# A change to a kernel

A Trainium2 kernel in Tile for eight cores. Each change is traced through the code before it is run; then its result is given, and at the end why.

## The inputs

From the reference program:

~~~python
D_MODEL = 1024
BATCH = 1
SEQ = 512
DEPTH = 2
POOL_WIDTH = D_MODEL // 4
FOURIER_WIDTH = D_MODEL // 4
ATTN_WIDTH = D_MODEL // 2
POOL_WINDOWS = (2, 4, 8, 16)
N_POOL_GROUPS = len(POOL_WINDOWS)
POOL_GROUP_DIM = POOL_WIDTH // N_POOL_GROUPS
N_FOURIER_GROUPS = 4
FOURIER_GROUP_DIM = FOURIER_WIDTH // N_FOURIER_GROUPS
ATTN_HEADS = 4
ATTN_HEAD_DIM = ATTN_WIDTH // (2 * ATTN_HEADS)
ATTN_V_DIM = 2 * ATTN_HEAD_DIM
Q_BLOCK = 128
D_FF = 2816
IN_COLS = POOL_WIDTH + FOURIER_WIDTH + 3 * ATTN_WIDTH
NORM_EPS = 1e-6
kernel_name = "hybrid_pool_fourier_diffattn_macaron_encoder"
_drawn_inputs = setup_float32
def setup_float32(seed: int = 0) -> dict:
    key = jax.random.key(0)
    ks = jax.random.split(key, 24)
    f32 = jnp.float32
    def nrm(k, shape, fan_in):
        return jax.random.normal(k, shape, f32) * (fan_in ** -0.5)
    def gain(k, shape):
        return 1.0 + 0.05 * jax.random.normal(k, shape, f32)
    return {
        "x": jax.random.normal(ks[0], (BATCH, SEQ, D_MODEL), f32),
        "ffn1_norm": gain(ks[1], (DEPTH, D_MODEL)),
        "ffn1_w_gate": nrm(ks[2], (DEPTH, D_MODEL, D_FF), D_MODEL),
        "ffn1_w_up": nrm(ks[3], (DEPTH, D_MODEL, D_FF), D_MODEL),
        "ffn1_w_down": nrm(ks[4], (DEPTH, D_FF, D_MODEL), D_FF),
        "mix_norm": gain(ks[5], (DEPTH, D_MODEL)),
        "w_in": nrm(ks[6], (DEPTH, D_MODEL, IN_COLS), D_MODEL),
        "pool_w": nrm(ks[7], (DEPTH, N_POOL_GROUPS, POOL_GROUP_DIM, POOL_GROUP_DIM), POOL_GROUP_DIM),
        "pool_scale": gain(ks[8], (DEPTH, POOL_WIDTH)),
        "fourier_w": nrm(ks[9], (DEPTH, FOURIER_WIDTH, FOURIER_WIDTH), FOURIER_WIDTH),
        "lam_q1": 0.1 * jax.random.normal(ks[10], (DEPTH, ATTN_HEAD_DIM), f32),
        "lam_k1": 0.1 * jax.random.normal(ks[11], (DEPTH, ATTN_HEAD_DIM), f32),
        "lam_q2": 0.1 * jax.random.normal(ks[12], (DEPTH, ATTN_HEAD_DIM), f32),
        "lam_k2": 0.1 * jax.random.normal(ks[13], (DEPTH, ATTN_HEAD_DIM), f32),
        "attn_head_norm": gain(ks[14], (DEPTH, ATTN_WIDTH)),
        "w_out": nrm(ks[15], (DEPTH, D_MODEL, D_MODEL), D_MODEL),
        "ffn2_norm": gain(ks[16], (DEPTH, D_MODEL)),
        "ffn2_w_gate": nrm(ks[17], (DEPTH, D_MODEL, D_FF), D_MODEL),
        "ffn2_w_up": nrm(ks[18], (DEPTH, D_MODEL, D_FF), D_MODEL),
        "ffn2_w_down": nrm(ks[19], (DEPTH, D_FF, D_MODEL), D_FF),
        "final_norm": gain(ks[20], (D_MODEL,)),
    }
def setup_float32(seed=0):
    import zlib
    import numpy as np
    out = dict(_drawn_inputs(seed))
    spreads = {}
    factors = {'lam_k1': 2.683}
    for name, (base, spread) in spreads.items():
        noise = np.random.default_rng([zlib.crc32(name.encode()), seed]).standard_normal(out[name].shape)
        drawn = base * np.exp(spread * noise) if base else spread * noise
        out[name] = __import__('jax').numpy.asarray(drawn.astype(out[name].dtype))
    for name, factor in factors.items():
        out[name] = (out[name] * factor).astype(out[name].dtype)
    return out
def setup_inputs():
    return {k: jnp.asarray(v).astype(jnp.bfloat16) for k, v in setup_float32(0).items()}
~~~

## The kernel

This version passes the check below. Parts that the changes do not touch are left out, as marked.

~~~python
import math
import ml_dtypes
import numpy as np
import concourse.bass as bass
from concourse import mybir
F32 = mybir.dt.float32
BF = mybir.dt.bfloat16
I32 = mybir.dt.int32
AF = mybir.ActivationFunctionType
OP = mybir.AluOpType
ET = mybir.EngineType
GROUPS = [list(range(8))]
EPS = 1e-6
WINDOWS = (2, 4, 8, 16)
SLOPES = [2.0 ** (-8.0 * (i + 1) / 4) for i in range(4)]
def input_shard_spec():
    s = ("core_a", "core_b", "hbm")
    return {
        "ffn1_w_gate": (None, None, s),
        "ffn1_w_up": (None, None, s),
        "ffn1_w_down": (None, s, None),
        "ffn2_w_gate": (None, None, s),
        "ffn2_w_up": (None, None, s),
        "ffn2_w_down": (None, s, None),
    }
def _bf(a):
    return np.ascontiguousarray(a).astype(ml_dtypes.bfloat16)
def _tables():
    p = np.arange(128)
    eye = np.eye(128)
    ident = _bf(np.concatenate([eye, 0.5 * eye, np.ones((128, 128))], axis=1))
    s = np.arange(512)
    ang = 2 * np.pi * ((s[:, None] * s[None, :]) % 512) / 512
    cs = np.stack([np.cos(ang), -np.sin(ang)], 0) / math.sqrt(512)
    dft = _bf(cs.reshape(2, 4, 128, 512).transpose(2, 0, 1, 3).reshape(128, 4096))
    pool = np.zeros((4, 512, 512))
    for g, w in enumerate(WINDOWS):
        left = w // 2
        right = w - 1 - left
        for t in range(512):
            lo, hi = max(t - left, 0), min(t + right + 1, 512)
            pool[g, lo:hi, t] += 1.0 / (hi - lo)
            pool[g, t, t] -= 1.0
    band = np.zeros((4, 128, 4, 144))
    for k in range(4):
        c0, c1 = max(0, 128 * k - 8), min(512, 128 * k + 136)
        band[:, :, k, : c1 - c0] = pool[:, 128 * k : 128 * k + 128, c0:c1]
    pool = _bf(band.reshape(512, 576))
    c = np.arange(64)
    a2 = 2 * np.pi * ((c[:, None] * c[None, :]) % 64) / 64
    cc, sc = np.cos(a2) / 8.0, np.sin(a2) / 8.0
    csm = np.zeros((2, 64, 64))
    for b in range(2):
        csm[b, :, 0:32] = cc[:, 32 * b : 32 * b + 32]
        csm[b, :, 32:64] = sc[:, 32 * b : 32 * b + 32]
    csm = _bf(csm.reshape(128, 64))
    y = np.arange(1024) - 384
    win = -np.abs(p[:, None] - y[None, :]).astype(np.float32)
    bias = np.concatenate([win * sl for sl in SLOPES], axis=0).astype(np.float32)
    lam = np.zeros((2, 258), np.float32)
    for l in range(2):
        lam[l, l * 128 : (l + 1) * 128] = -1.0
        lam[l, 256] = 0.8 - 0.6 * math.exp(-0.3 * l)
        lam[l, 257] = 1.0
    return ident, dft, pool, csm, bias, lam
def kernel(tc, ins, outs):
    nc = tc.nc
    PE, ACT, DVE, SP = nc.tensor, nc.scalar, nc.vector, nc.sync
    t_id, t_dft, t_pool, t_csm, t_bias, t_lam = [
        nc.inline_tensor(a, name=n)
        for a, n in zip(_tables(), ("c_id", "c_dft", "c_pool", "c_csm", "c_bias", "c_lam"))
    ]
    rank = SP.partition_id()
    arank = ACT.partition_id()
    head, qh = rank // 2, rank % 2
    ahead, aqh = arank // 2, arank % 2
    import contextlib
    with contextlib.ExitStack() as st:
        cpool = st.enter_context(tc.sbuf_pool(name="const", bufs=1))
        wpool = st.enter_context(tc.sbuf_pool(name="work", bufs=2))
        psum = st.enter_context(tc.psum_pool(name="psum", bufs=1))
        st.enter_context(tc.manual_schedule(engines={ET.PE, ET.Activation, ET.DVE, ET.Pool, ET.SP}))
        def big(shape, dt=F32):
            return psum.tile(shape, dt, name="big", tag="big", bufs=4)
        def aux(shape, dt=F32):
            return psum.tile(shape, dt, name="aux", tag="aux", bufs=1)
        def ssum(shape, dt=F32):
            return psum.tile(shape, dt, name="ss", tag="ss", bufs=1)
        def gated(dma, on):
            if on is not None:
                tc.add_manual_dep(
                    dma.ins, on.ins.name,
                    mybir.DependencyInfo(mybir.DependencyClass.Sync, mybir.DependencyReason.DATA),
                    reason="pace",
                )
        x2 = ins["x"][0] if len(ins["x"].shape) == 3 else ins["x"]
        xo = cpool.tile([32, 2, 1024], BF, name="xo")
        ident = cpool.tile([128, 384], BF, name="ident")
        rows0 = cpool.tile([8, 128], BF, name="rows0")
        rows = cpool.tile([60, 128], BF, name="rows")
        dum = cpool.tile([1, 2], F32, name="dum")
        DVE.memset(dum[:], 0.0)
        def warm_table(func):
            ACT.activation(dum[:, 1:2], dum[:, 0:1], func)
        ACT.dma_start(out=ident[:], in_=t_id[:, :])
        SP.dma_start(out=xo[:, 0, :], in_=x2[bass.ds(rank * 32, 32), :])
        ACT.dma_start(out=rows0[:], in_=ins["ffn1_norm"][0].rearrange("(k p) -> k p", p=128))
        SP.dma_start(out=xo[:, 1, :], in_=x2[bass.ds(rank * 32 + 256, 32), :])
        nc.gpsimd.memset(rows[:], 0.0)
        warm_table(AF.Silu)
        I1 = ident[:, 0:128]
        I05 = ident[:, 128:256]
        ONES = ident[:, 256:384]
        def load_rows():
            for i, nm in enumerate(("ffn1_norm", "mix_norm", "ffn2_norm")):
                nc.gpsimd.dma_start(out=rows[i * 16 : i * 16 + 16, :], in_=ins[nm][:, :].rearrange("l (k p) -> (l k) p", p=128))
            nc.gpsimd.dma_start(out=rows[48:56, :], in_=ins["final_norm"][:].rearrange("(k p) -> k p", p=128))
        def load_rows2(on):
            gated(SP.dma_start(out=rows[56:58, :], in_=ins["attn_head_norm"][:, bass.ds(head * 128, 128)]), on)
            gated(SP.dma_start(out=rows[58:60, 0:64], in_=ins["pool_scale"][:, bass.ds(head * 64, 64)]), on)
        wg, wu, wd = {}, {}, {}
        def ffn_loads(l, f):
            wg[l, f] = cpool.tile([128, 8, 352], BF, name=f"wg{l}{f}", tag=f"wg{f}")
            wu[l, f] = cpool.tile([128, 8, 352], BF, name=f"wu{l}{f}", tag=f"wu{f}")
            wd[l, f] = cpool.tile([128, 3, 1024], BF, name=f"wd{l}{f}", tag=f"wd{f}")
            g = ins[f"ffn{f}_w_gate"][l].rearrange("(k p) c -> p k c", p=128)
            u = ins[f"ffn{f}_w_up"][l].rearrange("(k p) c -> p k c", p=128)
            d = ins[f"ffn{f}_w_down"][l]
            out = []
            for k in (0, 4):
                out.append(lambda on, k=k: gated(SP.dma_start(out=wg[l, f][:, k : k + 4, :], in_=g[:, k : k + 4, :]), on))
                out.append(lambda on, k=k: gated(SP.dma_start(out=wu[l, f][:, k : k + 4, :], in_=u[:, k : k + 4, :]), on))
            out.append(lambda on: gated(SP.dma_start(out=wd[l, f][:, 0:2, :], in_=d[0:256, :].rearrange("(k p) c -> p k c", p=128)), on))
            out.append(lambda on: gated(SP.dma_start(out=wd[l, f][0:96, 2, :], in_=d[256:352, :]), on))
            return out
        first = ffn_loads(0, 1)
        for fn in first[:2]:
            fn(None)
        win, woa, wop, wof, fw, pw = {}, {}, {}, {}, {}, {}
        def mix_alloc(l):
            win[l] = cpool.tile([128, 8, 448], BF, name=f"win{l}", tag="win")
            woa[l] = cpool.tile([128, 1024], BF, name=f"woa{l}", tag="woa")
            wop[l] = cpool.tile([64, 1024], BF, name=f"wop{l}", tag="wop")
            wof[l] = cpool.tile([128, 2, 1024], BF, name=f"wof{l}", tag="wof")
            fw[l] = cpool.tile([64, 256], BF, name=f"fw{l}", tag="fw")
            pw[l] = cpool.tile([32, 64], BF, name=f"pw{l}", tag="pw")
        def mix_loads(l):
            mix_alloc(l)
            W = ins["w_in"][l].rearrange("(k p) c -> p k c", p=128)
            WO = ins["w_out"][l]
            out = []
            for o, base, n, mul in ((128, 1024, 128, head), (0, 512, 128, head), (256, 1536, 128, head)):
                out.append(lambda on, o=o, base=base, n=n, mul=mul: gated(
                    SP.dma_start(out=win[l][:, :, o : o + n], in_=W[:, :, bass.ds(mul * n + base, n)]), on))
            def small(on):
                gated(SP.dma_start(out=win[l][:, :, 384:416], in_=W[:, :, bass.ds(rank * 32, 32)]), on)
                gated(SP.dma_start(out=win[l][:, :, 416:448], in_=W[:, :, bass.ds(rank * 32 + 256, 32)]), on)
            out.append(small)
            def wo(on):
                gated(SP.dma_start(out=fw[l][:], in_=ins["fourier_w"][l][bass.ds(head * 64, 64), :]), on)
                gated(SP.dma_start(out=pw[l][:], in_=ins["pool_w"][l].rearrange("g c d -> (g c) d")[bass.ds(rank * 32, 32), :]), on)
                gated(SP.dma_start(out=wof[l][:], in_=WO[256:512, :].rearrange("(k p) c -> p k c", p=128)), on)
            out.append(wo)
            def wo2(on):
                gated(SP.dma_start(out=wop[l][:], in_=WO[bass.ds(head * 64, 64), :]), on)
                gated(SP.dma_start(out=woa[l][:], in_=WO[bass.ds(head * 128 + 512, 128), :]), on)
            out.append(wo2)
            return out
        dft = cpool.tile([128, 2, 4, 512], BF, name="dft")
        pmat = cpool.tile([128, 4, 144], BF, name="pmat")
        csm = cpool.tile([64, 64], BF, name="csm")
        bias = cpool.tile([128, 2, 512], F32, name="bias")
        def ld_small(on):
            gated(SP.dma_start(out=csm[:], in_=t_csm[bass.ds(qh * 64, 64), :]), on)
        def ld_bias(on):
            for h in range(2):
                gated(SP.dma_start(out=bias[:, h, :], in_=t_bias[bass.ds(head * 128, 128), bass.ds((384 - 256 * h) - qh * 128, 512)]), on)
        def ld_dft(on, i):
            gated(SP.dma_start(out=dft[:, i], in_=t_dft[:, i * 2048 : (i + 1) * 2048].rearrange("p (k t) -> p k t", k=4)), on)
        def ld_pool(on):
            gated(SP.dma_start(out=pmat[:], in_=t_pool[bass.ds(head * 128, 128), :].rearrange("p (k t) -> p k t", k=4)), on)
        res = [psum.tile([128, 8, 32], F32, name=f"res{h}", bufs=1) for h in range(2)]
        gcol0 = cpool.tile([128, 8], F32, name="gcol0")
        for h in range(2):
            if h == 1:
                tp0 = ssum([128, 8], BF)
                PE.transpose(tp0[:], rows0[:], I1[0:8, 0:8])
                DVE.tensor_copy(gcol0[:], tp0[:])
            for d in range(8):
                PE.matmul(res[h][:, d, :], xo[:, h, d * 128 : (d + 1) * 128], I1[0:32, 0:32],
                          start=(d == 0), stop=(d == 7), skip_group_check=True)
        gcol = cpool.tile([128, 60], F32, name="gcol")
        def gains():
            tp = aux([128, 60], BF)
            PE.transpose(tp[:], rows[:], I1[0:60, 0:60])
            DVE.tensor_copy(gcol[:], tp[:])
            DVE.tensor_scalar(out=gcol[:, 48:56], in0=tp[:, 48:56], scalar1=0.375, scalar2=None, op0=OP.mult)
        hT = [cpool.tile([128, 8, 8, 32], BF, name=f"hT{h}") for h in range(2)]
        recv = [cpool.tile([128, 8, 256], BF, name=f"recv{h}") for h in range(2)]
        send = [cpool.tile([128, 8, 8, 32], BF, name=f"send{h}") for h in range(2)]
        class Block:
            def __init__(self, outs_):
                self.outs = outs_
                self.cm = tc.collective(replica_groups=GROUPS, shared_outs=outs_, sems=len(outs_))
                self.cc = self.cm.__enter__()
                self.left = len(outs_)
            def fire(self, i, in_ap, **kw):
                sem = self.cc.sems[i]
                inc = self.cc.remote_dma_broadcast_einops(self.outs[i], in_ap, remote_sem=sem, **kw)
                self.cc.wait_inc(sem, inc, acquire=[self.outs[i]])
                self.left -= 1
                if self.left == 0:
                    self.cm.__exit__(None, None, None)
        def keep_warm(n, dst=None):
            t = big([128, 512]) if dst is None else dst
            for _ in range(n):
                PE.matmul(t[:, 0:256], ONES, ident[:, 0:256], start=True, stop=True, skip_group_check=True)
        def flat(t):
            return t.rearrange("p a b c -> p a (b c)")
        def flat4(t):
            return t.rearrange("p a b c -> p (a b c)")
        hTq = [flat4(hT[h][:]).rearrange("p (q r k i) -> p q r k i", q=2, r=8, k=8) for h in range(2)]
        sendq = [[flat4(send[h][:])[:, q * 1024 : (q + 1) * 1024].rearrange("p (s d i) -> p s d i", s=8, d=8) for q in range(2)] for h in range(2)]
        recvq = [[recv[h][:].rearrange("p a b -> p (a b)")[:, q * 1024 : (q + 1) * 1024].rearrange("p (r f) -> p r f", r=8) for q in range(2)] for h in range(2)]
        A2A = dict(rearrange="R p S f -> S p R f")
        AG = dict(repeat="R p f -> S p R f")
        state = {}
        def open_chain(h):
            state["blk"] = Block([recv[h][:], flat(hT[h][:])])
        def fire_a2a(h, i=0):
            state["blk"].fire(i, flat(send[h][:]), **A2A)
        def reduce_in(h, scale_ap):
            def go():
                for r in range(8):
                    PE.matmul(res[h][:].rearrange("p a b -> p (a b)"), scale_ap, recv[h][:, r, :],
                              start=False, stop=(r == 7), skip_group_check=True)
            return go
        def reduce_pre(h, scale_ap):
            box = {}
            def add():
                box["t"] = wpool.tile([128, 4, 256], BF, name="radd", bufs=1)
                DVE.tensor_tensor(out=box["t"][:], in0=recv[h][:, 0:4, :], in1=recv[h][:, 4:8, :], op=OP.add)
            def go():
                for r in range(4):
                    PE.matmul(res[h][:].rearrange("p a b -> p (a b)"), scale_ap, box["t"][:, r, :],
                              start=False, stop=(r == 3), skip_group_check=True)
            return add, go
        def reduce_q(h, q, scale_ap):
            for r in range(8):
                mm = PE.matmul(res[h][:, :, q * 16 : q * 16 + 16], scale_ap, recvq[h][q][:, r, :],
                               start=False, stop=(r == 7), skip_group_check=True)
            return mm
        def rsqrt_steps(src, scale, n, eps=EPS, parts=128, ready=False):
            t = wpool.tile([128, 5, n], F32, name=f"rq{n}")
            v, y, a, b, r = (t[:parts, i] for i in range(5))
            steps = []
            if ready:
                v = src
            else:
                steps.append(lambda: DVE.tensor_scalar(out=v, in0=src, scalar1=scale, scalar2=eps, op0=OP.mult, op1=OP.add))
            steps.append(lambda: DVE.tensor_scalar(out=y.bitcast(I32), in0=v.bitcast(I32), scalar1=-0.5, scalar2=float(0x5F3759DF), op0=OP.mult, op1=OP.add))
            if n == 1:
                steps.append(lambda: DVE.tensor_scalar(out=a, in0=y, scalar1=y, scalar2=v, op0=OP.mult, op1=OP.mult))
            else:
                steps.append(lambda: DVE.tensor_tensor(out=b, in0=y, in1=y, op=OP.mult))
                steps.append(lambda: DVE.tensor_tensor(out=a, in0=b, in1=v, op=OP.mult))
            steps.append(lambda: DVE.scalar_tensor_tensor(out=b, in0=a, scalar=-10.0 / 3.0, in1=a, op0=OP.add, op1=OP.mult))
            steps.append(lambda: DVE.scalar_tensor_tensor(out=r, in0=b, scalar=5.0, in1=y, op0=OP.add, op1=OP.mult))
            return steps, r
        def rsqrt(src, scale, shape, **kw):
            steps, r = rsqrt_steps(src, scale, shape[1], **kw)
            for fn in steps:
                fn()
            return r
        rb = cpool.tile([128, 256], F32, name="rb")
        rbv = rb[:].rearrange("p (r i) -> p r i", r=8)
        def norm_pieces(h, gc, gt=None, idx=1):
            box = {}
            def p1():
                xg = wpool.tile([128, 8, 32], F32, name="xg")
                sq = wpool.tile([128, 8, 32], BF, name="sq")
                ACT.activation(sq[:], res[h][:], AF.Square)
                DVE.tensor_tensor(out=xg[:], in0=res[h][:], in1=(gt or gcol)[:, gc : gc + 8].unsqueeze(2).to_broadcast([128, 8, 32]), op=OP.mult)
                box.update(sq=sq, xg=xg)
            def p2():
                ss = ssum([128, 32])
                for d in range(8):
                    PE.matmul(ss[:], ONES, box["sq"][:, d, :], start=(d == 0), stop=(d == 7))
                rs = rsqrt(ss[:], 1.0 / 1024, [128, 32])
                hh = wpool.tile([128, 8, 32], BF, name="hh")
                DVE.scalar_tensor_tensor(out=hh[:], in0=box["xg"][:], scalar=0.375, in1=rs.unsqueeze(1).to_broadcast([128, 8, 32]), op0=OP.mult, op1=OP.mult)
                state["blk"].fire(idx, hh[:].rearrange("p a b -> p (a b)"), **AG)
            return p1, p2, box
        def gain16(gc):
            return gcol[:, gc : gc + 8].unsqueeze(2).to_broadcast([128, 8, 16])
        def norm_q(h, q, gc, idx):
            box = {}
            r_ = res[h][:, :, q * 16 : q * 16 + 16]
            def p1():
                box["xg"] = wpool.tile([128, 8, 16], F32, name="xg16")
                box["sq"] = wpool.tile([128, 8, 16], BF, name="sq16")
                ACT.activation(box["sq"][:], r_, AF.Square)
                DVE.tensor_tensor(out=box["xg"][:], in0=r_, in1=gain16(gc), op=OP.mult)
            def sums():
                ss = ssum([128, 16])
                for d in range(8):
                    PE.matmul(ss[:], ONES, box["sq"][:, d, :], start=(d == 0), stop=(d == 7))
                steps, rs = rsqrt_steps(ss[:], 1.0 / 1024, 16)
                def last_step():
                    hh = wpool.tile([128, 8, 16], BF, name="hh16")
                    DVE.scalar_tensor_tensor(out=hh[:], in0=box["xg"][:], scalar=0.375, in1=rs.unsqueeze(1).to_broadcast([128, 8, 16]), op0=OP.mult, op1=OP.mult)
                    state["blk"].fire(idx, hh[:].rearrange("p a b -> p (a b)"), **AG)
                return steps + [last_step]
            return p1, sums
        def late_q(h, gc, idx):
            box = {}
            def p1(q):
                xg = wpool.tile([128, 8, 16], BF, name="xgb16")
                DVE.tensor_tensor(out=xg[:], in0=res[h][:, :, q * 16 : q * 16 + 16], in1=gain16(gc), op=OP.mult)
                state["blk"].fire(idx + q, xg[:].rearrange("p a b -> p (a b)"), **AG)
                if q == 1:
                    box["sq"] = wpool.tile([128, 8, 32], BF, name="sq")
                    ACT.activation(box["sq"][:], res[h][:], AF.Square)
            def p2():
                ss = aux([128, 32])
                for d in range(8):
                    PE.matmul(ss[:], ONES, box["sq"][:, d, :], start=(d == 0), stop=(d == 7))
                rs = rsqrt(ss[:], 1.0 / 1024, [128, 32])
                state["blk"].fire(idx + 2, rs, **AG)
            return p1, p2
        def late_norm(h, gc, gt=None, idx=0):
            box = {}
            def p1():
                xg = wpool.tile([128, 8, 32], BF, name="xgb")
                sq = wpool.tile([128, 8, 32], BF, name="sq")
                box["xg"] = DVE.tensor_tensor(out=xg[:], in0=res[h][:], in1=(gt or gcol)[:, gc : gc + 8].unsqueeze(2).to_broadcast([128, 8, 32]), op=OP.mult)
                state["blk"].fire(idx, xg[:].rearrange("p a b -> p (a b)"), **AG)
                ACT.activation(sq[:], res[h][:], AF.Square)
                box["sq"] = sq
            def p2():
                ss = ssum([128, 32])
                for d in range(8):
                    PE.matmul(ss[:], ONES, box["sq"][:, d, :], start=(d == 0), stop=(d == 7))
                rs = rsqrt(ss[:], 1.0 / 1024, [128, 32])
                state["blk"].fire(idx + 1, rs, **AG)
            return p1, p2, box
        ev = {"n": 0}
        def evac(out, in_):
            ev["n"] += 1
            if ev["n"] % 2:
                return DVE.tensor_copy(out, in_)
            return ACT.activation(out, in_, AF.Copy)
        state["blk"] = Block([flat(hT[0][:]), rbv, flat(hT[1][:])])
        p1, p2, box = late_norm(0, 0, gt=gcol0)
        p1()
        p2()
        for fn in first[2:4]:
            fn(box["xg"])
        p1, p2, _ = norm_pieces(1, 0, gt=gcol0, idx=2)
        p1()
        p2()
        keep_warm(5)
        load_rows()
        for fn in first[4:]:
            fn(box["xg"])
        last = {"mm": None}
        def MM(*a, **k):
            last["mm"] = PE.matmul(*a, **k)
            return last["mm"]
        ffn_act = {}
        def ffn_units(l, f, h, late=False, qin=False, qout=False):
            units = []
            act = wpool.tile([128, 3, 256], BF, name="act")
            ffn_act[0] = act
            rhs = (lambda k: hTq[h].rearrange("p q r k i -> p r q k i")[:, :, :, k, :]) if qin else (lambda k: hT[h][:, :, k, :])
            def gate(ft):
                M = 128 if ft < 2 else 96
                box = {}
                def part(which, k0):
                    def go():
                        if "pg" not in box:
                            box["pg"] = big([128, 2, 256])
                        w = (wg if which == 0 else wu)[l, f]
                        for k in range(k0, k0 + 4):
                            MM(box["pg"][:M, which, :], w[:, k, ft * 128 : ft * 128 + M], rhs(k),
                               start=(k == 0 and (which == 0 or not late)), stop=(k == 7), skip_group_check=True)
                        if which == 1 and k0 == 4:
                            sil = wpool.tile([128, 256], BF, name="sil")
                            if late:
                                gu = wpool.tile([128, 2, 256], F32, name="gu")
                                for i in range(2):
                                    DVE.scalar_tensor_tensor(out=gu[:M, i], in0=box["pg"][:M, i, :], scalar=0.375, in1=rb[:M], op0=OP.mult, op1=OP.mult)
                                g_, u_ = gu[:M, 0], gu[:M, 1]
                            else:
                                g_, u_ = box["pg"][:M, 0, :], box["pg"][:M, 1, :]
                            ACT.activation(sil[:M], g_, AF.Silu)
                            DVE.tensor_tensor(out=act[:M, ft, :], in0=sil[:M], in1=u_, op=OP.mult)
                    return go
                if late and ft == 0:
# ... lines 400 to 402 left out
            def down(j, fts):
                def go():
                    if j not in pos:
                        pos[j] = (aux if j == 0 else big)([128, 2, 256])
                    po = pos[j]
                    for i in range(2):
                        d = 2 * j + i
                        for ft in fts:
                            K = 128 if ft < 2 else 96
                            MM(po[:, i, :], wd[l, f][:K, ft, d * 128 : (d + 1) * 128], act[:K, ft, :],
                               start=(ft == 0 and i == 0), stop=(ft == 2 and i == 1), skip_group_check=True)
                    if 2 not in fts:
                        return
                    dst = send[h][:, :, 2 * j : 2 * j + 2, :].rearrange("p s d i -> p d s i")
                    src = po[:].rearrange("p d (s i) -> p d s i", s=8)
                    evac(dst, src)
                return go
            def down_q(q, jj, fts):
                def go():
                    if (q, jj) not in pos:
                        pos[q, jj] = (aux if (q, jj) == (0, 0) else big)([128, 4, 128])
                    pt = pos[q, jj]
                    for i in range(4):
                        d = 4 * jj + i
                        for ft in fts:
                            K = 128 if ft < 2 else 96
                            MM(pt[:, i, :], wd[l, f][:K, ft, d * 128 : (d + 1) * 128],
                               act[:K, ft, :].rearrange("p (s i) -> p s i", s=8)[:, :, q * 16 : q * 16 + 16],
                               start=(ft == 0 and i == 0), stop=(ft == 2 and i == 3), skip_group_check=True)
                    if 2 in fts:
                        evac(sendq[h][q][:, :, 4 * jj : 4 * jj + 4, :].rearrange("p s d i -> p d s i"), pt[:].rearrange("p d (s i) -> p d s i", s=8))
                        if jj == 1:
                            state["blk"].fire(q, flat(sendq[h][q]), **A2A)
                return go
            for ft in range(3):
# ... lines 438 to 445 left out
        def run(units, inserts):
            for i, u in enumerate(units):
                for fn in inserts.get(i, ()):
                    fn()
                u()
            for i in sorted(inserts):
                if i >= len(units):
                    for fn in inserts[i]:
                        fn()
        def paced(loads, positions, inserts):
            for fn, p in zip(loads, positions):
                inserts.setdefault(p, []).append(lambda fn=fn: fn(last["mm"]))
        def chain_inserts(h, sc, gc, at=(5, 7, 9), idx=1):
            p1, p2, _ = norm_pieces(h, gc, idx=idx)
            add, red = reduce_pre(h, sc)
            return {at[0]: [add], at[1]: [red, p1], at[2]: [p2]}
        lamt = cpool.tile([2, 258], F32, name="lamt")
        lv = cpool.tile([2, 4, 64], BF, name="lv")
        nlam = [cpool.tile([128, 1], F32, name=f"nlam{l}") for l in range(2)]
        w2 = [cpool.tile([96, 1024], BF, name=f"w2{l}") for l in range(2)]
        hns = cpool.tile([128, 2], F32, name="hns")
        def lam_setup():
            ACT.dma_start(out=lamt[:], in_=t_lam[:, :])
            for i, nm in enumerate(("lam_q1", "lam_k1", "lam_q2", "lam_k2")):
                ACT.dma_start(out=lv[:, i, :], in_=ins[nm][:, :])
        lsum = cpool.tile([2, 4], F32, name="lsum")
        def lam_exp():
            for i in range(2):
                lp = wpool.tile([2, 64], F32, name="lp")
                DVE.tensor_tensor(out=lp[:], in0=lv[:, 2 * i, :], in1=lv[:, 2 * i + 1, :], op=OP.mult)
                DVE.tensor_reduce(out=lsum[:, i : i + 1], in_=lp[:], axis=mybir.AxisListType.X, op=OP.add)
            ACT.activation(lsum[:, 2:4], lsum[:, 0:2], AF.Exp)
        def lam_fin():
            DVE.tensor_tensor(out=lsum[:, 0:1], in0=lsum[:, 2:3], in1=lsum[:, 3:4], op=OP.subtract)
            DVE.tensor_tensor(out=lsum[:, 1:2], in0=lsum[:, 0:1], in1=lamt[:, 256:257], op=OP.add)
            for l in range(2):
                lam_init = 0.8 - 0.6 * math.exp(-0.3 * l)
                DVE.tensor_scalar(out=hns[:, l : l + 1], in0=gcol[:, 56 + l : 57 + l], scalar1=0.375 * (1.0 - lam_init), scalar2=None, op0=OP.mult)
        def lam_spread():
            for l in range(2):
                pl = big([128, 1])
                PE.matmul(pl[:], lamt[:, l * 128 : (l + 1) * 128], lsum[:, 1:2], start=True, stop=True)
                DVE.tensor_copy(nlam[l][:], pl[:])
        pts = cpool.tile([64, 32], BF, name="pts")
        mts = cpool.tile([128, 2, 64], BF, name="mts")
        def prep_a(l):
            pt = big([64, 32], BF)
            PE.transpose(pt[:], pw[l][:], I1[0:32, 0:32])
            mt = big([128, 2, 64])
            for k in range(2):
                PE.matmul(mt[:, k, :], fw[l][:, k * 128 : (k + 1) * 128], csm[:], start=True, stop=True)
            DVE.tensor_scalar(out=pts[:], in0=pt[:], scalar1=gcol[0:64, 58 + l : 59 + l], scalar2=None, op0=OP.mult)
            DVE.tensor_copy(mts[:], mt[:])
        def prep_b(l, ns):
            for n in ns:
                pg = big([96, 512])
                for k in range(2):
                    PE.matmul(pg[0:64, :], mts[:, k, :], wof[l][:, k, n * 512 : (n + 1) * 512], start=(k == 0), stop=(k == 1))
                PE.matmul(pg[64:96, :], pts[:], wop[l][:, n * 512 : (n + 1) * 512], start=True, stop=True)
                ACT.activation(w2[l][:, n * 512 : (n + 1) * 512], pg[:], AF.Copy)
        kT = cpool.tile([128, 512], BF, name="kT")
        qT = cpool.tile([128, 2, 128], BF, name="qT")
        vu = cpool.tile([128, 4, 192], BF, name="vu")
        zT = cpool.tile([96, 512], BF, name="zT")
        oT = [cpool.tile([128, 128], BF, name=f"oT{h}") for h in range(2)]
        ppid = PE.partition_id()
        def mixer(l, early=()):
# ... lines 513 to 515 left out
            def win_k(h):
                pk = big([128, 256])
                for k in range(8):
                    MM(pk[:], win[l][:, k, 128:256], hT[h][:, :, k, :], start=(k == 0), stop=(k == 7))
                ACT.activation(kT[:, h * 256 : (h + 1) * 256], pk[:], AF.Copy)
            def win_kq(q):
                if q == 0:
                    zb["k"] = big([128, 256])
                pk = zb["k"]
                for k in range(8):
                    MM(pk[:, q * 128 : q * 128 + 128], win[l][:, k, 128:256], hTq[1][:, q, :, k, :], start=(q == 0 and k == 0), stop=(q == 1 and k == 7), skip_group_check=True)
                if q == 1:
                    ACT.activation(kT[:, 256:512].rearrange("p (r q i) -> p q r i", r=8, q=2), pk[:].rearrange("p (q r i) -> p q r i", q=2, r=8), AF.Copy)
            def win_c(h):
                hc = wpool.tile([128, 8, 256], BF, name="hc")
                DVE.tensor_copy(hc[:].rearrange("p k (r i) -> p k r i", r=8), hT[h][:].rearrange("p r k i -> p k r i"))
                hcs[h] = hc
            def win_cq(q):
                if q == 0:
                    hcs[1] = wpool.tile([128, 8, 256], BF, name="hc")
                DVE.tensor_copy(hcs[1][:].rearrange("p k (r q i) -> p k r q i", r=8, q=2)[:, :, :, q, :], hTq[1][:, q].rearrange("p r k i -> p k r i"))
            def win_q(h):
                pq = big([128, 128])
                for k in range(8):
                    if h == 0:
                        rhs = hT[0][:, bass.ds((ppid % 2) * 4, 4), k, :]
                    else:
                        rhs = hTq[1].rearrange("p q r k i -> p r q k i")[:, bass.ds((ppid % 2) * 4, 4), :, k, :]
                    MM(pq[:], win[l][:, k, 0:128], rhs, start=(k == 0), stop=(k == 7))
                ACT.activation(qT[:, h, :], pq[:], AF.Copy, scale=0.125)
            def win_v(h, t, ks=range(8)):
                if t == 0 and ks[0] == 0:
                    zb["v", h] = (ssum if h else big)([128, 2, 192])
                pv = zb["v", h]
                for k in ks:
                    MM(pv[:, t, :], hcs[h][:, k, t * 128 : t * 128 + 128], win[l][:, k, 256:448], start=(k == 0), stop=(k == 7), skip_group_check=True)
            def evac_v(h):
                DVE.tensor_copy(vu[:, 2 * h : 2 * h + 2, :], zb["v", h][:])
            def four(t0, t1, copy=True):
                if "z" not in zb:
                    zb["z"] = aux([96, 512])
# ... lines 557 to 564 left out
            def score(h):
                for j in range(2):
                    s = big([128, 512])
                    MM(s[:], qT[64 * j : 64 * j + 64, h, :], kT[64 * j : 64 * j + 64, :], start=True, stop=True)
                    S[h, j] = s
            def smax(h, j):
                if j == 0:
                    st_[h] = wpool.tile([128, 8], F32, name="stt")
                stt = st_[h]
                sb = wpool.tile([128, 512], F32, name=f"sb{j}")
                DVE.tensor_tensor_reduce(out=sb[:], in0=S[h, j][:], in1=bias[:, h, :], scale=-1.0, scalar=3.0e38,
                                         op0=OP.add, op1=OP.min, accum_out=stt[:, j : j + 1])
                pr[h, j, "sb"] = sb
            def sexp(h, j):
                stt = st_[h]
                sb = pr[h, j, "sb"]
                p = wpool.tile([128, 512], BF, name=f"p{j}")
                ACT.activation(p[:], sb[:], AF.Exp, bias=stt[:, j : j + 1], scale=-1.0, accum_out=stt[:, 2 + j : 3 + j])
                pr[h, j] = p
            def pre_coef(h):
                stt = st_[h]
                return [
                    lambda: DVE.tensor_scalar(out=stt[:, 6:7], in0=stt[:, 2:3], scalar1=nlam[l][:], scalar2=None, op0=OP.mult),
                    lambda: DVE.tensor_scalar(out=stt[:, 7:8], in0=stt[:, 2:3], scalar1=stt[:, 2:3], scalar2=EPS, op0=OP.mult, op1=OP.mult),
                ]
            def coef(h):
                stt = st_[h]
                cd = wpool.tile([128, 128], BF, name="cd")
                pr[h, "d"] = cd
                return [
                    lambda: DVE.reciprocal(stt[:, 4:5], stt[:, 3:4]),
                    lambda: DVE.tensor_scalar(out=cd[:], in0=I1, scalar1=stt[:, 6:7], scalar2=stt[:, 4:5], op0=OP.mult, op1=OP.mult),
                ]
            def ptr(h, j):
                if j == 0:
                    pr[h, "t"] = (aux if h else big)([128, 4, 128])
                for t in range(4):
                    MM(pr[h, "t"][:, t, :], pr[h, j][:, t * 128 : (t + 1) * 128], I1 if j == 0 else pr[h, "d"][:],
                       start=(j == 0 and t == 0), stop=(j == 1 and t == 3), skip_group_check=True)
            def pcopy(h):
                pT = wpool.tile([128, 4, 128], BF, name="pT")
                ACT.activation(pT[:], pr[h, "t"][:], AF.Copy)
                pr[h, "T"] = pT
            def pv(h):
                if h == 0:
                    pr["o"] = ssum([128, 4, 128])
                o = pr["o"][:, h, :]
                for t in range(4):
                    MM(o, pr[h, "T"][:, t, :], vu[:, t, 0:128], start=(t == 0), stop=(t == 3), skip_group_check=True)
            def osq(h):
                sq = wpool.tile([128, 128], F32, name="osq")
                pr[h, "ss"] = wpool.tile([128, 1], F32, name="oss")
                ACT.activation(sq[:], pr["o"][:, h, :], AF.Square, accum_out=pr[h, "ss"][:])
            def onorm(h, fill=(), hold=False):
                stt = st_[h]
                v = wpool.tile([128, 1], F32, name="ov")
                DVE.tensor_scalar(out=v[:], in0=pr[h, "ss"][:], scalar1=1.0 / 128, scalar2=stt[:, 7:8], op0=OP.mult, op1=OP.add)
                steps, rr = rsqrt_steps(v[:], None, 1, ready=True)
                on = wpool.tile([128, 128], BF, name="on")
# ... lines 624 to 632 left out
            def osel(h):
                ot = pr["o"][:, 2 + h, :]
                MM(ot, pr[h, "n"][:], I1, start=True, stop=True, skip_group_check=True)
                ACT.activation(oT[h][:], ot, AF.Copy)
            po = {}
            def wout_lin(h, js):
                for j in js:
                    po[h, j] = big([128, 2, 256])
                    for i in range(2):
                        d = 2 * j + i
                        MM(po[h, j][:, i, :], w2[l][:, d * 128 : (d + 1) * 128], zT[:, h * 256 : (h + 1) * 256],
                           start=(i == 0), stop=False, skip_group_check=True)
            def wout_att(h, js):
                for j in js:
                    for i in range(2):
                        d = 2 * j + i
                        MM(po[h, j][:, i, bass.ds((ppid % 2) * 128, 128)], woa[l][:, d * 128 : (d + 1) * 128], oT[h][:], start=False, stop=(i == 1), skip_group_check=True)
                    (DVE.tensor_copy if j == 3 else ACT.copy)(send[h][:, :, 2 * j : 2 * j + 2, :].rearrange("p s d i -> p d s i"), po[h, j][:].rearrange("p d (s i) -> p d s i", s=8))
            def wout_lin_q(q):
                for jj in range(2):
                    po[q, jj] = big([128, 4, 128])
                    for i in range(4):
                        d = 4 * jj + i
                        MM(po[q, jj][:, i, :], w2[l][:, d * 128 : (d + 1) * 128], zT[:, 0:256].rearrange("p (r q i) -> p q r i", r=8, q=2)[:, q],
                           start=(i == 0), stop=False, skip_group_check=True)
# ... lines 658 to 710 left out
            nxt = ffn_loads(l, 2)
            for fn in nxt:
                fn(last["mm"])
            win_q(1)
            score(0)
# ... lines 716 to 723 left out
            win_v(1, 1)
            state["blk"] = Block([recvq[0][0], recvq[0][1], flat(hTq[0][:, 0]), flat(hTq[0][:, 1]), rbv, recv[1][:], flat(hT[1][:])])
            ptr(0, 0)
            pa, pb = pre_coef(0)
            for fn in [pa] + coef(0) + [pb]:
                fn()
            four(0, 1)
            evac_v(1)
# ... lines 732 to 741 left out
            onorm(0, pre_coef(1) + coef(1))
            keep_warm(12)
            osel(0)
            wout_lin_q(0)
# ... lines 746 to 753 left out
            osq(1)
            p1, p2 = late_q(0, l * 8 + 32, 2)
            idle = pr[1, "t"][:].rearrange("p a b -> p (a b)")
            reduce_q(0, 0, I1)
            p1(0)
            onorm(1, hold=True)
            wout_lin(1, (2, 3))
            reduce_q(0, 1, I1)
            p1(1)
            pr[1, "last"]()
            keep_warm(8, idle)
            osel(1)
            p2()
            wout_att(1, range(4))
            warm_table(AF.Silu)
            fire_a2a(1, 5)
        lam_setup()
        outg = cpool.tile([32, 8, 1024], BF, name="outg")
        def open_quarters(outs_):
            state["blk"] = Block([recvq[1][0], recvq[1][1]] + outs_)
        for l in range(2):
            ins_ = {}
            if l == 0:
                ml = mix_loads(0)
                paced(ml[:4] + [load_rows2], (0, 1, 2, 3, 4), ins_)
            else:
                ins_ = chain_inserts(1, I05, l * 8)
                paced(ml[3:], (2, 2, 3), ins_)
            ins_.setdefault(12, []).append(lambda: open_chain(0))
            run(ffn_units(l, 1, 0, late=(l == 0)), ins_)
            fire_a2a(0)
            ins_ = {5: [gains]} if l == 0 else {}
            for k, v in chain_inserts(0, I05, l * 8 + 16).items():
                ins_.setdefault(k, []).extend(v)
            early = []
            if l == 0:
                paced([ml[4], ml[5], ld_small], (2, 3, 3), ins_)
                early = [ld_bias, lambda on: ld_dft(on, 0), lambda on: ld_dft(on, 1), ld_pool]
            ins_.setdefault(12, []).append(lambda: open_quarters([flat(hTq[1][:, 0]), flat(hTq[1][:, 1])]))
            run(ffn_units(l, 1, 1, qout=True), ins_)
            mixer(l, early)
            ins_ = chain_inserts(1, I1, l * 8 + 32, idx=6, at=(6, 8, 10))
            if l == 0:
                ins_[12] = [lambda: open_chain(0)]
                nx1 = ffn_loads(1, 1)
                paced(nx1[:4], (2, 3, 4, 5), ins_)
            else:
                def open_last():
                    state["blk"] = Block([recv[0][:], outg[:]])
                ins_[12] = [open_last]
            run(ffn_units(l, 2, 0, late=True, qin=True), ins_)
            fire_a2a(0)
            if l == 0:
                ins_ = chain_inserts(0, I05, 8)
                ml = mix_loads(1)
                paced(nx1[4:] + ml[:3], (2, 2, 3, 3, 13), ins_)
                ins_.setdefault(12, []).append(lambda: open_chain(1))
                run(ffn_units(l, 2, 1), ins_)
                fire_a2a(1)
        o2 = outs[0][0] if len(outs[0].shape) == 3 else outs[0]
        outd = [cpool.tile([32, 8, 512], BF, name=f"outd{q}") for q in range(2)]
        def fin_a(h, t0, n):
            sq = wpool.tile([128, 8, n], BF, name=f"fsq{n}")
            xg = wpool.tile([128, 8, n], BF, name=f"fxg{n}")
            r_ = res[h][:, :, t0 : t0 + n]
            ACT.activation(sq[:], r_, AF.Square)
            DVE.tensor_tensor(out=xg[:], in0=r_, in1=gcol[:, 48:56].unsqueeze(2).to_broadcast([128, 8, n]), op=OP.mult)
            return sq, xg
        def fin_b1(sq, xg, n):
            ss = ssum([n, 1])
            for d in range(8):
                PE.matmul(ss[:], sq[:, d, :], ONES[:, 0:1], start=(d == 0), stop=(d == 7))
            tf = [big([n, 5, 128], BF), big([n, 3, 128], BF)]
            for d in range(8):
                PE.transpose(tf[d // 5][:, d % 5, :], xg[:, d, :], I1)
            return tf, ss
        def fin_b2(ss, n):
            return rsqrt(ss[:], 1.0 / 1024, [n, 1], parts=n)
        def fin_b3(tf, rs2, n):
            ho = wpool.tile([n, 1024], BF, name=f"ho{n}", bufs=1 if n == 32 else 2)
            ACT.activation(ho[:, 640:1024], tf[1][:].rearrange("p a b -> p (a b)"), AF.Copy, scale=rs2)
            dv = DVE.tensor_scalar(out=ho[:, 0:640], in0=tf[0][:].rearrange("p a b -> p (a b)"), scalar1=rs2, scalar2=None, op0=OP.mult)
            return ho, dv
        fbox = {}
        def fin_0a():
            reduce_in(0, I05)()
            fbox["a"] = fin_a(0, 0, 32)
        def fin_0():
            tf, ss = fin_b1(*fbox["a"], 32)
            ho, _ = fin_b3(tf, fin_b2(ss, 32), 32)
            state["blk"].fire(1, ho[:], **AG)
        run(ffn_units(1, 2, 1, qout=True), {6: [fin_0a], 8: [fin_0], 12: [lambda: open_quarters([outd[0][:], outd[1][:]])]})
        for q in range(2):
            mm = reduce_q(1, q, I05)
        gated(SP.dma_start(out=o2[0:256, :].rearrange("(r i) d -> i r d", r=8), in_=outg[:]), mm)
        sq, xg = fin_a(1, 0, 32)
        ss = ssum([32, 1])
        for d in range(8):
            PE.matmul(ss[:], sq[:, d, :], ONES[:, 0:1], start=(d == 0), stop=(d == 7))
        tf = [big([32, 4, 128], BF) for _ in range(2)]
        for d in range(8):
            PE.transpose(tf[d // 4][:, d % 4, :], xg[:, d, :], I1)
        rs = fin_b2(ss, 32)
        for q in range(2):
            hd = wpool.tile([32, 512], BF, name="hd")
            src = tf[q][:].rearrange("p a b -> p (a b)")
            if q == 0:
                DVE.tensor_scalar(out=hd[:], in0=src, scalar1=rs, scalar2=None, op0=OP.mult)
            else:
                ACT.activation(hd[:], src, AF.Copy, scale=rs)
            state["blk"].fire(2 + q, hd[:], **AG)
        for q in range(2):
            SP.dma_start(out=o2[256:512, q * 512 : (q + 1) * 512].rearrange("(r i) d -> i r d", r=8), in_=outd[q][:])
~~~

## The check

Each version is built for the chip and then run in the instruction-level simulator with its race detector on. The run must end, and the outputs must be finite and agree with the reference within bounds. A version can fail by a data race, a semaphore race, a deadlock, NaN or inf, wrong values, a read of memory that it has not written, or a refusal by the build. The simulator fills memory that was never written with NaN and refuses most reads of bytes that still belong to an earlier tile. Tile gives a tile its slot at its first write; tiles of one tag take their slots in the order in which the code first writes them, while other ready work may be reordered; a deadlock over slots is found when the kernel is built. The race detector takes semaphore waits and drains, with what follows from them, as order. Queue order serves between TensorE's matmuls and transposes, except in the row-tile case below; on another engine it does not order a compute instruction's write after an earlier compute instruction's read, whatever the distance. It also counts as data races, when nothing orders them, two engines on one PSUM bank and 32-partition quadrant, reads included; two matmuls from different row tiles of one tiling mode into one bank and quadrant; and two Pool instructions in which different Q7 cores both read or both write the same 16 partitions, the cores being counted from each operand's start partition. A wait on an engine's compute instruction covers its earlier compute instructions. Most reads of SBUF or PSUM bytes last written under another tensor's name are refused, padding included.

## Change 1, to the kernel above

~~~diff
--- before.py
+++ after.py
@@ -70,10 +70,6 @@
         nc.inline_tensor(a, name=n)
         for a, n in zip(_tables(), ("c_id", "c_dft", "c_pool", "c_csm", "c_bias", "c_lam"))
     ]
-    rank = SP.partition_id()
-    arank = ACT.partition_id()
-    head, qh = rank // 2, rank % 2
-    ahead, aqh = arank // 2, arank % 2
     import contextlib
     with contextlib.ExitStack() as st:
         cpool = st.enter_context(tc.sbuf_pool(name="const", bufs=1))
@@ -102,10 +98,18 @@
         DVE.memset(dum[:], 0.0)
         def warm_table(func):
             ACT.activation(dum[:, 1:2], dum[:, 0:1], func)
+        xa = wpool.tile([128, 8, 256], BF, name="hc")
+        xav = xa[:].rearrange("p a b -> p (a b)").rearrange("p (t d) -> p t d", t=2)
+        wz = cpool.tile([128, 256], BF, name="wz")
+        DVE.memset(wz[:], 0.0)
+        ones32 = cpool.tile([128, 128], F32, name="ones32")
+        nc.gpsimd.memset(ones32[:], 1.0)
+        for t in range(2):
+            SP.dma_start(out=xav[:, t, :], in_=x2[t * 128 : t * 128 + 128, :])
         ACT.dma_start(out=ident[:], in_=t_id[:, :])
-        SP.dma_start(out=xo[:, 0, :], in_=x2[bass.ds(rank * 32, 32), :])
         ACT.dma_start(out=rows0[:], in_=ins["ffn1_norm"][0].rearrange("(k p) -> k p", p=128))
-        SP.dma_start(out=xo[:, 1, :], in_=x2[bass.ds(rank * 32 + 256, 32), :])
+        rank = SP.partition_id()
+        head, qh = rank // 2, rank % 2
         nc.gpsimd.memset(rows[:], 0.0)
         warm_table(AF.Silu)
         I1 = ident[:, 0:128]
@@ -134,7 +138,16 @@
             out.append(lambda on: gated(SP.dma_start(out=wd[l, f][0:96, 2, :], in_=d[256:352, :]), on))
             return out
         first = ffn_loads(0, 1)
-        for fn in first[:2]:
+        g_ = ins["ffn1_w_gate"][0].rearrange("(k p) c -> p k c", p=128)
+        u_ = ins["ffn1_w_up"][0].rearrange("(k p) c -> p k c", p=128)
+        for k in (0, 4):
+            SP.dma_start(out=wg[0, 1][:, k : k + 4, 0:256], in_=g_[:, k : k + 4, 0:256])
+            SP.dma_start(out=wu[0, 1][:, k : k + 4, 0:256], in_=u_[:, k : k + 4, 0:256])
+        for h in range(2):
+            SP.dma_start(out=xo[:, h, :], in_=x2[bass.ds(rank * 32 + 256 * h, 32), :])
+        SP.dma_start(out=wg[0, 1][:, :, 256:352], in_=g_[:, :, 256:352])
+        SP.dma_start(out=wu[0, 1][:, :, 256:352], in_=u_[:, :, 256:352])
+        for fn in first[4:]:
             fn(None)
         win, woa, wop, wof, fw, pw = {}, {}, {}, {}, {}, {}
         def mix_alloc(l):
@@ -181,14 +194,11 @@
             gated(SP.dma_start(out=pmat[:], in_=t_pool[bass.ds(head * 128, 128), :].rearrange("p (k t) -> p k t", k=4)), on)
         res = [psum.tile([128, 8, 32], F32, name=f"res{h}", bufs=1) for h in range(2)]
         gcol0 = cpool.tile([128, 8], F32, name="gcol0")
-        for h in range(2):
-            if h == 1:
-                tp0 = ssum([128, 8], BF)
-                PE.transpose(tp0[:], rows0[:], I1[0:8, 0:8])
-                DVE.tensor_copy(gcol0[:], tp0[:])
-            for d in range(8):
-                PE.matmul(res[h][:, d, :], xo[:, h, d * 128 : (d + 1) * 128], I1[0:32, 0:32],
-                          start=(d == 0), stop=(d == 7), skip_group_check=True)
+        def res_init():
+            for h in range(2):
+                for d in range(8):
+                    PE.matmul(res[h][:, d, :], xo[:, h, d * 128 : (d + 1) * 128], I1[0:32, 0:32],
+                              start=(d == 0), stop=(d == 7), skip_group_check=True)
         gcol = cpool.tile([128, 60], F32, name="gcol")
         def gains():
             tp = aux([128, 60], BF)
@@ -350,19 +360,40 @@
             if ev["n"] % 2:
                 return DVE.tensor_copy(out, in_)
             return ACT.activation(out, in_, AF.Copy)
-        state["blk"] = Block([flat(hT[0][:]), rbv, flat(hT[1][:])])
-        p1, p2, box = late_norm(0, 0, gt=gcol0)
-        p1()
-        p2()
-        for fn in first[2:4]:
-            fn(box["xg"])
-        p1, p2, _ = norm_pieces(1, 0, gt=gcol0, idx=2)
-        p1()
-        p2()
-        keep_warm(5)
+        state["blk"] = Block([flat(hT[1][:])])
+        wt = big([128, 512])
+        for _ in range(10):
+            PE.matmul(wt[:, 0:256], wz[:, 0:128], wz[:], start=True, stop=True, skip_group_check=True)
+        tp0 = ssum([128, 8], BF)
+        PE.transpose(tp0[:], rows0[:], I1[0:8, 0:8])
+        DVE.tensor_copy(gcol0[:], tp0[:])
+        xss = cpool.tile([128, 2], F32, name="xss")
+        xsq = wpool.tile([128, 1024], BF, name="radd", bufs=1)
+        ACT.activation(xsq[:], xav[:, 0, :], AF.Square, accum_out=xss[:, 0:1])
+        for t in range(2):
+            for kk in range(2):
+                xt = big([128, 4, 128], BF)
+                for k in range(4):
+                    PE.transpose(xt[:, k, :], xav[:, t, (4 * kk + k) * 128 : (4 * kk + k + 1) * 128], I1)
+                dst = hT[0][:, 4 * t : 4 * t + 4, 4 * kk : 4 * kk + 4, :]
+                if t == 0:
+                    DVE.tensor_tensor(out=dst.rearrange("p r k i -> p k r i"), in0=xt[:].rearrange("p k (r i) -> p k r i", r=4),
+                                      in1=gcol0[:, 4 * kk : 4 * kk + 4].unsqueeze(2).unsqueeze(3).to_broadcast([128, 4, 4, 32]), op=OP.mult)
+                else:
+                    for k in range(4):
+                        ACT.activation(dst[:, :, k, :], xt[:, k, :].rearrange("p (r i) -> p r i", r=4), AF.Copy, scale=gcol0[:, 4 * kk + k : 4 * kk + k + 1])
+        xsq2 = wpool.tile([128, 1024], BF, name="radd", bufs=1)
+        DVE.tensor_tensor_reduce(out=xsq2[:], in0=xav[:, 1, :], in1=xav[:, 1, :], scale=1.0, scalar=0.0, op0=OP.mult, op1=OP.add, accum_out=xss[:, 1:2])
+        xr = rsqrt(xss[:], 1.0 / 1024, [128, 2])
+        xdg = wpool.tile([128, 2, 128], F32, name="xg")
+        for t in range(2):
+            DVE.tensor_scalar(out=xdg[:, t, :], in0=I1, scalar1=xr[:, t : t + 1], scalar2=None, op0=OP.mult)
+        def first_scales():
+            prb = aux([128, 256])
+            PE.matmul(prb[:], ones32[:], xdg[:].rearrange("p a b -> p (a b)"), start=True, stop=True)
+            ACT.activation(rb[:], prb[:], AF.Copy)
+        chain_b = norm_pieces(1, 0, gt=gcol0, idx=0)
         load_rows()
-        for fn in first[4:]:
-            fn(box["xg"])
         last = {"mm": None}
         def MM(*a, **k):
             last["mm"] = PE.matmul(*a, **k)
@@ -778,8 +809,12 @@
                 paced(ml[:4] + [load_rows2], (0, 1, 2, 3, 4), ins_)
             else:
                 ins_ = chain_inserts(1, I05, l * 8)
-                paced(ml[3:], (2, 2, 3), ins_)
+                paced(ml[2:], (2, 2, 3, 3), ins_)
             ins_.setdefault(12, []).append(lambda: open_chain(0))
+            if l == 0:
+                ins_[4] = [first_scales] + ins_.get(4, [])
+                ins_[5] = [res_init, chain_b[0]]
+                ins_[7] = [chain_b[1]]
             run(ffn_units(l, 1, 0, late=(l == 0)), ins_)
             fire_a2a(0)
             ins_ = {5: [gains]} if l == 0 else {}
@@ -806,7 +841,7 @@
             if l == 0:
                 ins_ = chain_inserts(0, I05, 8)
                 ml = mix_loads(1)
-                paced(nx1[4:] + ml[:3], (2, 2, 3, 3, 13), ins_)
+                paced(nx1[4:] + ml[:2], (2, 2, 3, 3), ins_)
                 ins_.setdefault(12, []).append(lambda: open_chain(1))
                 run(ffn_units(l, 2, 1), ins_)
                 fire_a2a(1)
~~~

### Trace

1. Hunks in order.
 - `rank`/`head`/`qh` move later on SP, and `arank`, `ahead`, `aqh` go.
 - New: `xa` (tag `hc`), `wz`, `ones32`, two loads of x rows 0-255.
 - `first[0:4]` is replaced by column-split loads of `wg`/`wu`, with the `xo` loads between them. `first[4:]` is issued at once.
 - The `res` matmuls become `res_init`.
 - The first Block loses `hT[0]` and `rbv`. `hT[0]` is built locally through four `big` tiles; `xss`, `xsq`, `xsq2` (tag `radd`), `xdg` (tag `xg`) and `first_scales` (`aux`, writes `rb`) are new.
 - Layer 0's inserts gain entries at 4, 5 and 7.
 - `ml[2]` moves from the end of layer 0 to the start of layer 1.

2. Moved rank and loads. SP computes `rank` before `xo` uses it, and `head` is used only inside closures called later. PE has its own `ppid`. `ahead` and `aqh` have no use in the printed lines. Weight coverage: k = 0 and 4 give columns 0:256 for all eight k, then 256:352 for all eight k. Nothing of `wg[0,1]` or `wu[0,1]` stays unwritten; `first[4:]` covers `wd`.

3. Does `hT[0]` get the right layout? `hT[0][p, r, k, i]` must hold x[32r+i, 128k+p] times gain. For t=0, kk=0, `xt[:, k, :]` is the transpose of rows 0-127, column block k; its free index splits as (r i) with r=4, into r 0..3, k 0..3. For t=1, kk=1 it is rows 128-255, blocks 4-7, into r 4..7, k 4..7, with ACT scaling by column 4+k of `gcol0`. All 8 by 8 blocks are written, so the layout closes.

4. Operand rules. The DVE `tensor_tensor` has one PSUM input and three free dimensions (k, r, i), fitting three 3-D patterns. A bf16 PSUM read is legal for VectorE and ScalarE. A transpose writes its input dtype, and each run is 128 elements, even and aligned, so the transposes place every element correctly. `xt` is 1 KiB, within a bank. `ones32` and `xdg` are both fp32, and `prb` is 256 fp32 columns. `ACT.activation(..., scale=gcol0[...])` takes a per-partition scalar, which the Trainium skill allows.

5. Slots. `big` has four: `wt`, then `xt` 1 to 3 fill them. `xt` 4 needs `wt`'s, whose matmuls are earlier on PE and which has no reader. The first `pg` then needs `xt` 1's, whose DVE reader precedes it and depends only on PE work already issued. `radd` has one: `xsq` (ACT) ends before `xsq2` (DVE), and ACT does not wait on `xsq2`. `ss`: `tp0` is read by the `gcol0` copy before the chain needs it. `aux`: `prb` is read by ACT and then free. No cycle appears.

6. Sums. `accum_out` of column 0 is ACT's Square; column 1 is the DVE product with op1=add from 0.0. `rsqrt` with n=2 takes the general branch, and both columns are written. `xdg` is diag(xr[:, t]); ones transposed times it puts token t*128+i's scale at column t*128+i on every partition, which is `rb`'s index 32r+i. The factor 0.375 is still applied in the gate. The values agree.

7. Who writes `rb` before its first read? Formerly the first Block delivered `rbv` before any FFN unit. Now only `ACT.activation(rb[:], prb[:], AF.Copy)` inside `first_scales` does, and it runs where `run` reaches `inserts[4]`: before unit 4, after units 0 to 3. The reader is in `part`: `if which == 1 and k0 == 4:` with `late` does `in1=rb[:M]`.

8. Which unit is that for ft=0? `part` runs `for k in range(k0, k0 + 4)`, with `which` in {0, 1} and eight k blocks, so a gate has exactly four parts: (0,0), (1,0), (0,4), (1,4) in some order. The start flag `which == 0 or not late` makes gate k=0 the opener, and both up halves follow it. The order list (400-402) and the unit loop (438-445) are left out. Four parts make at most four units, 0 to 3, if the printed `for ft in range(3):` adds gates in ft order. `open_chain(0)` at 12 hands over `hT[0]`, which fits three gates of four units before it.

9. Follow the run: inserts 0, unit 0, and so on up to insert 3, unit 3. Unit 3 at the latest issues the up half, k=4..7, and then the DVE `scalar_tensor_tensor` with `rb[:128]`. Only then does insert 4 issue the `prb` matmul and the ACT write. Could dependencies reorder this? The read is traced before the write, so the later write becomes a write after a read and waits for the DVE. Nothing else printed touches `rb` earlier: the Block listing `rbv` comes in the mixer. The DVE would read bytes nobody has written. Only an interleaving of ft=0 with ft=1 in the unseen loop would move the read past 4.

10. Remaining inserts. `res_init` at 5 writes both `res` before `chain_b[0]` reads `res[1]`, and layer 0's `chain_inserts(0, ...)` comes a run later. `chain_b[1]` at 7 fires index 0 of a one-output Block, bringing `left` to 0 before `open_chain(0)` at 12. `xdg` is read at 4, before the next `xg` matters.

11. `ml` split: `nx1[4:] + ml[:2]` is four loads for four positions; `ml[2:]` is four loads for (2, 2, 3, 3). `win[1]` is still loaded before layer 1's mixer. SBUF growth is about 1.2 KiB. The Pool memsets start at partition 0, so core ownership is consistent.

12. Weighing. Layout, slots, operands and collectives close. The one open failure is the position of `first_scales`: at index 4 it is expected to follow the first read of `rb`, which the four-part gate puts at unit 3 or before. If so, it is met on every schedule, in the first FFN, as a read of never-written SBUF. The reservation is the unseen unit order. The forecast is a read of unwritten memory.

Verdict before the run: it reads memory that it has not written, or goes out of bounds (chance of passing: 30 in 100).

### Result

The version read memory that it had not written, or went out of bounds.

~~~text
concourse.bass_interp.WorkerFailure: Worker process crashed during simulation: 1 (exit code 1), 2 (exit code 1), 3 (exit code 1), 4 (exit code 1), 5 (exit code 1), 6 (exit code 1), 7 (exit code 1), 8 (exit code 1)
Worker 1 raised RuntimeError: Attempt to read data for sbuf tensor rb_151 (id: 29) accessed memory that's uninitialized
(The other workers' errors are in this exception's `raised`, and on stderr.)
~~~

## Trying a fix

Step 9 found it: in every worker, `in1=rb[:M]` reads `rb_151` before insert 4 runs `first_scales`, its only earlier writer. The unit order is left out; insert 0, ahead of every unit, surely puts the write first.

~~~diff
--- before.py
+++ after.py
@@ -813,5 +813,5 @@
             ins_.setdefault(12, []).append(lambda: open_chain(0))
             if l == 0:
-                ins_[4] = [first_scales] + ins_.get(4, [])
+                ins_[0] = [first_scales] + ins_.get(0, [])
                 ins_[5] = [res_init, chain_b[0]]
                 ins_[7] = [chain_b[1]]
~~~

`run` executes insert 0 before any unit, so the ACT write of all 256 columns of `rb` precedes every gate's read. `prb` needs only `ones32` and `xdg`, both traced earlier, and `aux` is free then, so no slot cycle appears. The paced loads at 0 and 4 stay. No space is added. The remaining risk is a fault in the local `hT[0]`, the late `res_init` or the collectives that the early stop hid. Chance of passing: 80 in 100.

The patched version passed the check.

The run confirms that the write now precedes every read of `rb` and cures the fault; the patched version was not run on a chip. The run does not show which unit reads first. The order is likely more than needed, since `prb` now stands ahead of units 0 to 3 on PE. Insert 0 is not the only sure place: a call before `run` would do too.

## Why change 1 failed

An insert that makes the first write of a buffer has to be issued before the unit that first reads it: `run` executes `inserts[i]` before unit i, and Tile takes its dependencies in the order the code writes. Before the change the first Block listed `rbv`, and the FFN's reads waited for that delivery. A chip (not run) would be harmed: the gate and up products of ft = 0 would be scaled by whatever bytes the SBUF held. This follows from the code's order.

The trace in hindsight. Steps 7 to 9 decided it, and they hold. Steps 8 and 9 rested on left-out lines (400-402 and 438-445) and said so. The failing run settles that the first read comes before insert 4, against an interleaving of ft = 0 with ft = 1 that would move it later; the pass at insert 0 does not tell which of units 0 to 3 it is. Step 11's 1.2 KiB counts only what is added: the change also drops the only printed call of `late_norm`, whose `xgb` tag held two tiles of 512 bytes per partition. The four parts per gate, the `nx1[4:] + ml[:2]` count of four and the four `big` slots all recount. The other doubts closed in steps 3 to 6, 10 and 11 met no failure in the patched version, which differs from the failing one only in the insert position.

To carry over. When a buffer delivered by a collective is instead computed by an inserted step, find the unit that first reads it and check that the insert index is no greater than that unit's, since `run` calls inserts before the unit of the same index.
